# A change to a kernel

A Trainium2 kernel in raw Bass. Each change is traced through the code before it is run; then its result is given, and at the end why.

## The inputs

From the reference program:

~~~python
D_MODEL = 1024
BATCH = 1
SEQ = 512
DEPTH = 1
CHUNK = 64
N_MEM = 256
HEAD_DIM = 64
FOX_HEADS = 8
CHUNK_HEADS = 8
FOX_WIDTH = FOX_HEADS * HEAD_DIM
CHUNK_WIDTH = CHUNK_HEADS * HEAD_DIM
IN_COLS = 3 * FOX_WIDTH + FOX_HEADS + 3 * CHUNK_WIDTH
Q_BLOCK = 128
LEFT_CHUNKS = 8
REL_CLIP = 128
NUM_REL = CHUNK + REL_CLIP
MEM_HEADS = 4
MEM_HEAD_DIM = D_MODEL // MEM_HEADS
D_FF = -(-8 * D_MODEL // 768) * 256
EPS = 1e-6
NEG_INF = -1e30
N_MIXERS = 3
ATTN_GROUPS = ((128, 1), (512, 4), (2048, 16))
ATTN_N_GROUPS = len(ATTN_GROUPS)
ATTN_HEADS_PER_GROUP = 8
ATTN_HEAD_DIM = 64
ATTN_BLOCK = 128
ATTN_GROUP_WIDTH = ATTN_HEADS_PER_GROUP * ATTN_HEAD_DIM
ATTN_IN_WIDTH = ATTN_N_GROUPS * 3 * ATTN_GROUP_WIDTH
CONV_CHANNELS = D_MODEL
CONV_WIDTH = 31
HGRN_EXPAND = 128
HGRN_HEADS = D_MODEL // HGRN_EXPAND
HGRN_KEY_DIM = HGRN_HEADS * HGRN_EXPAND
HGRN_HEAD_V = D_MODEL // HGRN_HEADS
HGRN_VALUE_DIM = HGRN_HEADS * HGRN_HEAD_V
HGRN_CHUNK = 64
FFN_HIDDEN = 2816
def setup_inputs(seed=0):
    out = dict(first_inputs(seed))
    for name, value in second_inputs(seed + 1).items():
        if name != "x":
            out[name + "_2"] = value
    return out
def setup_inputs(seed=0):
    import zlib
    import numpy as np
    out = dict(_drawn_inputs(seed))
    spreads = {}
    factors = {'mixer_norm_2': 8.0,
     'ffn_norm_2': 6.859,
     'attn_q_gain_2': 8.0,
     'attn_k_gain_2': 8.0,
     'ffn_conv_b_2': 7.098}
    for name, (base, spread) in spreads.items():
        noise = np.random.default_rng([zlib.crc32(name.encode()), seed]).standard_normal(out[name].shape)
        drawn = base * np.exp(spread * noise) if base else spread * noise
        out[name] = __import__('jax').numpy.asarray(drawn.astype(out[name].dtype))
    for name, factor in factors.items():
        out[name] = (out[name] * factor).astype(out[name].dtype)
    return out
~~~

## The kernel

This version passes the check below. Parts that the changes do not touch are left out, as marked.

~~~python
import concourse.bass as bass
from concourse import mybir
from contextlib import ExitStack
S = 512
D = 1024
KT = D // 128
N_MEM = 256
HEADS = 8
HW = 512
N_REL = 192
D_FF = 2816
FT = D_FF // 128
IN_COLS = 3080
EPS = 1e-6
NEG = -1e30
# ... lines 16 to 24 stand in the diff
    ("ffn_up", 22, 2, 2, "dve"), ("ffn_down", 11, 1, 0, ""),
    ("dil_in", 18, 2, 2, "dve"), ("dil_out", 2, 4, 4, "dve"),
    ("conv_up", 22, 2, 2, "dve"), ("conv_down", 11, 1, 0, ""),
]
class Gemm:
    def __init__(self, name, chunks, signals, tiles, freed_by, chunk0, signal0, freed0):
        self.name, self.chunks, self.signals, self.tiles = name, chunks, signals, tiles
        self.freed_by, self.chunk0, self.signal0, self.freed0 = freed_by, chunk0, signal0, freed0
        self.signal_end = signal0 + chunks * signals
        self.freed_end = freed0 + chunks * tiles
def plan():
    gemms, chunk, signal, freed = {}, 0, 0, {"act": 0, "dve": 0, "": 0}
    for name, n, signals, tiles, by in GEMMS:
        gemms[name] = Gemm(name, n, signals, tiles, by, chunk, signal, freed[by])
        chunk, signal, freed[by] = chunk + n, signal + n * signals, freed[by] + n * tiles
    return gemms, chunk
class Chunk:
    def __init__(self, gemm, i, per, o):
        at = gemm.chunk0 + o
        self.gemm, self.i, self.o, self.slot_o = gemm, i, o, o % 2
        self.c, self.g = i * per + o, i * per + at
        self.slot, self.next_slot = at % 2, (at + 1) % 2
        self.next_loads = i * (per // 2 * 32) + ((at + 1) // 2 * 32 + 32)
        self.before = i * (per * gemm.signals) + (gemm.signal0 + o * gemm.signals)
        self.freed = i * (per * gemm.tiles) + (gemm.freed0 + o * gemm.tiles)
        self.first = isinstance(i, int) and self.g == 0
        self.first_of_gemm = isinstance(i, int) and self.c == 0
        self.second_of_gemm = isinstance(i, int) and self.c == 1
        self.last_of_gemm = isinstance(i, int) and self.c == gemm.chunks - 1
        self.last = self.last_of_gemm and gemm.name == GEMMS[-1][0]
def over_chunks(eng, gemm, body, peel=0, tail=0):
    odd = gemm.chunks % 2
    tail = tail or (odd and gemm.chunks > 1)
    if odd:
        body(Chunk(gemm, 0, 2, 0))
    for t in range(peel):
        for s in range(2):
            body(Chunk(gemm, t, 2, s + odd))
    turns = gemm.chunks // 2 - peel - tail
    if turns > 0:
        with eng.Fori(0, turns) as i:
            for s in range(2):
                body(Chunk(gemm, i, 2, s + odd + 2 * peel))
    for t in range(tail):
        for s in range(2):
            body(Chunk(gemm, turns + peel + t, 2, s + odd))
def pool_splits(ch):
    return ch.gemm.name == "dil_in" or (
        ch.gemm.name in ("mem_q", "ffn_up", "conv_up") and (ch.first_of_gemm or ch.second_of_gemm))
def two_blocks_kernel(nc, A, out):
    F, R = mybir.dt.float32, mybir.dt.float32r
    ALU, ACT, AX = mybir.AluOpType, mybir.ActivationFunctionType, mybir.AxisListType
    ds = bass.ds
    G, TOTAL = plan()
# ... lines 79 to 103 left out
    with ctx:
        def sb(name, shape, dt=F):
            return ctx.enter_context(nc.sbuf_tensor(name, shape, dt))
        def sem(name):
            return ctx.enter_context(nc.semaphore(name))
# ... lines 109 to 111 left out
        a_hi = sb("a_hi", [128, KT, S], R)
        a_lo = sb("a_lo", [128, KT, S], R)
        x_t = sb("x_t", [128, KT, S])
        arena = sb("arena", [128, 21504])
        work = sb("work", [128, 3072])
        masks = sb("masks", [128, 896], R)
        ident = sb("ident", [128, 128])
# ... lines 119 to 121 left out
        ones = sb("ones", [128, 128])
        mean_head = sb("mean_head", [128, 128])
        std = sb("std", [128, S])
# ... lines 125 to 127 left out
        rstd = sb("rstd", [128, S])
        mix_gain = sb("mix_gain", [128, KT])
        vec = sb("vec", [128, 3 * 128])
        gate_bias = sb("gate_bias", [8, 1])
        eps = sb("eps", [128, 1])
        x_sq = sb("x_sq", [128, 4])
        x_std = sb("x_std", [128, 4])
        x_rstd = sb("x_rstd", [128, 4])
# ... lines 136 to 152 left out
        ps = ctx.enter_context(nc.psum_tensor("ps", [128, 8, 512], F))
        rel_dram = nc.dram_tensor("rel_dram", [HEADS, 640], F, kind="Internal").ap()
        def region(start, *shape):
            n = 1
            for d in shape:
                n *= d
            ap = arena[:, start:start + n]
            if len(shape) == 2:
                ap = ap.rearrange("p (a b) -> p a b", b=shape[1])
            return ap
        def slots(start, n, width):
            return work[:, start:start + n * width].rearrange("p (a b) -> p a b", b=width)
        def flat(start, n):
            return arena[:, ds(start, n)]
        def pair_of_hidden(c):
            return flat(c * (2 * S), 2 * S).rearrange("p (a n) -> p a n", a=2)
        QK_1, V_1, REL, HEADS_1, Y_1, MEM_K, MEM_V, MEM_Q, V_2 = (
            0, 8192, 12288, 16384, 4096, 0, 2048, 8192, 12288)
        v_1 = region(8192, 8, HW)
        rel = region(12288, HEADS, S)
        rel_rows = arena[0:HEADS, 12288:12288 + 640]
        rel_back = region(16384, HEADS, S)
        rel_pad = region(0, 2, S)
        causal_made = region(20864, 128)
# ... lines 177 to 183 stand in the diff
        mem_v = region(2048, 2, D)
        mem_q_pad = region(12288, 4, S)
        hidden = region(0, FT, S)
        y_ffn = region(12288, KT, S)
        gate_act = region(16384, 2, S)
        conv = region(17408, 4, S)
        up = region(19456, 4, S)
        v_2 = region(12288, 12, HW)
# ... lines 192 to 194 left out
        decay = masks[:, 0:512]
# ... lines 196 to 203 left out
        square_sum = slots(4 * S, 1, S)[:, 0, :]
        diagonal = slots(5 * S, 1, S)[:, 0, :]
        eps_mean = square_sum
        x_squares = {"mem_pre": y_1, "ffn_pre": y_1, "mixer_2": y_ffn, "ffn_2": y_ffn}
        vec_rows = region(20480, 3, 128)
        raw_loaded = [sem("raw_loaded_0"), sem("raw_loaded_1")]
        weights_hi = sem("weights_hi")
        weights_split = sem("weights_split")
        tile_done = sem("tile_done")
# ... lines 213 to 220 stand in the diff
        out_stored = sem("out_stored")
        const_step, const_ready, mask_step, mask_ready = (
            sem("const_step"), sem("const_ready"), sem("mask_step"), sem("mask_ready"))
        vec_cleared, vec_turned, vec_ready = sem("vec_cleared"), sem("vec_turned"), sem("vec_ready")
        gate_step, decay_ready = sem("gate_step"), sem("decay_ready")
        rel_row, rel_ready, rel_padded = sem("rel_row"), sem("rel_ready"), sem("rel_padded")
        bias_open = sem("bias_open")
        scores_done, max_done, probs_done, turned, turned_read, values_done, recip_done, heads_done = (
            sem(n) for n in ("scores_done", "max_done", "probs_done", "turned", "turned_read",
                             "values_done", "recip_done", "heads_done"))
        q_padded = sem("q_padded")
        packed_hi, packed_lo = sem("packed_hi"), sem("packed_lo")
        pad_cleared, pad_1_cleared, pad_2_cleared = sem("pad_cleared"), sem("pad_1_cleared"), sem("pad_2_cleared")
        row_step, heads_scaled = sem("row_step"), sem("heads_scaled")
        silu_done, gate_scaled, up_scaled = sem("silu_done"), sem("gate_scaled"), sem("up_scaled")
        rows_free = {n: sem(f"rows_free_{n}") for n in ("ffn_up", "conv_up")}
        x_added = {n: sem(f"x_added_{n}") for n in ("mix_post", "mem_post", "ffn_post")}
        hidden_written, hidden_hi, hidden_split = sem("hidden_written"), sem("hidden_hi"), sem("hidden_split")
# ... lines 239 to 245 left out
        x_block2, x_final = sem("x_block2"), sem("x_final")
        freed_down, down_done = sem("freed_down"), [sem("down_done_1"), sem("down_done_2")]
        out_turned, out_copied = sem("out_turned"), sem("out_copied")
        class Norm:
            def __init__(self, n, more):
                self.sq, self.added, self.sum, self.std, self.inverse, self.spread = (
                    sem(f"{n}_{s}") for s in ("sq", "added", "sum", "std", "inverse", "spread"))
                self.value, self.rstd, self.hi, self.ready = (
                    sem(f"{n}_{s}") if s in more else None for s in ("value", "rstd", "hi", "ready"))
        norms = {n: Norm(n, ("value",)) for n in ("mix_post", "mem_post", "ffn_post")}
        norms.update({n: Norm(n, ("rstd", "hi", "ready")) for n in ("mem_pre", "ffn_pre", "mixer_2", "ffn_2")})
        class Turn:
            def __init__(self, turned, hi, read, before):
                self.turned, self.hi, self.read, self.before = turned, hi, read, before
        turns = {n: Turn(*(sem(f"{n}_{s}") for s in ("turned", "hi", "read")), 0) for n in ("x", "xs", "mem", "mix")}
        mix = turns["mix"]
        turns["memo"] = Turn(mix.turned, mix.hi, mix.read, KT)
        turns["dil"] = Turn(mix.turned, mix.hi, mix.read, 2 * KT)
# ... lines 264 to 269 stand in the diff
        def in_order_of(name, tile):
            return tile.rearrange("p (j r) -> p j r", r=4) if name == "mixer_2" else tile
        def vcol(name, k):
            return vec[:, ds(k + VEC[name], 1)]
        class Units:
# ... lines 275 to 289 left out
            def turned(self, u):
# ... lines 291 to 439 left out
        def _(sp):
# ... lines 441 to 459 left out
            def load_vectors():
# ... lines 461 to 472 left out
                for name, key in (("q_gain", "attn_q_gain_2"), ("k_gain", "attn_k_gain_2")):
                    for half in range(2):
                        at = VEC[name]
# ... lines 476 to 495 left out
        def _(pool):
            pool.memset(ident[:, :], 0.0).then_inc(const_step, 1)
            pool.memset(causal_made, 0.0).then_inc(const_step, 1)
            pool.memset(sel_col[:, :], 0.0).then_inc(const_step, 1)
            pool.memset(ones[:, :], 1.0).then_inc(const_ready, 1)
            for n in ("mix_post", "mem_post", "ffn_post"):
                pool.sem_inc(norms[n].added, CREDIT)
            pool.memset(decay.bitcast(F), 0.0).then_inc(const_ready, 1)
            pool.wait_ge(const_step, 3)
            pool.affine_select(out=ident[:, :], in_=ident[:, :], compare_op=ALU.not_equal, fill=1.0,
                               base=0, pattern=[[-1, 128]], channel_multiplier=1).then_inc(const_ready, 1)
            pool.affine_select(out=causal_made, in_=causal_made, compare_op=ALU.is_ge, fill=NEG,
                               base=0, pattern=[[-1, 128]], channel_multiplier=1).then_inc(const_ready, 1)
            pool.affine_select(out=sel_col[:, :], in_=sel_col[:, :], compare_op=ALU.not_equal, fill=-1.0,
                               base=0, pattern=[[-1, HEADS]], channel_multiplier=1).then_inc(const_step, 1)
            pool.wait_ge(const_step, 4)
            pool.affine_select(out=sel_col[:, :], in_=sel_col[:, :], compare_op=ALU.not_equal, fill=-1.0,
                               base=-32, pattern=[[-1, HEADS]], channel_multiplier=1).then_inc(const_ready, 1)
# ... lines 514 to 520 stand in the diff
            pool.tensor_copy(rel, rel_back[:, :, ::-1]).then_inc(rel_row, 1)
            pool.wait_ge(rel_row, 3)
            pool.memset(rel[0:64, :, S - 64:S], NEG).then_inc(rel_ready, 1)
            pool.wait_ge(rel_ready, 1)
            for b in range(2):
# ... lines 526 to 558 left out
            def split_lo(ch):
                pool.wait_ge(weights_split, ch.g + (1 + CREDIT))
                pool.wait_ge(weights_hi, ch.g + 2)
                pool.tensor_tensor(w_lo[:, ch.next_slot, :], raw[:, ch.next_slot, :],
                                   w_hi[:, ch.next_slot, :].bitcast(F), ALU.subtract).then_inc(weights_split, 1)
# ... lines 564 to 606 left out
        def _(act):
            def split_hi(ch):
                act.wait_ge(raw_loaded[ch.next_slot], ch.next_loads)
                if not ch.first:
                    act.wait_ge(tile_done, ch.before)
                act.activation(w_hi[:, ch.next_slot, :], raw[:, ch.next_slot, :], ACT.Copy).then_inc(weights_hi, 1)
            def load_root(n):
                act.activation(ahead_of_root[:, n:n + 1], eps[:, :], ACT.Sqrt)
# ... lines 615 to 636 left out
            def turned_hi(turn, tiles, gain, columns):
                for f in range(tiles):
                    act.wait_ge(turn.turned, turn.before + f + 1)
                    act.activation(columns(a_hi, f), ps[:, 4 + f % 4, :].rearrange("p (r j) -> p r j", r=4),
                                   ACT.Identity, scale=1.0 if gain is None else gain(f)).then_inc(turn.hi, 1)
# ... lines 642 to 644 left out
            def tiles_out(name, write, norm=None, split_ahead=False):
                def body(ch):
                    if not (split_ahead and ch.first_of_gemm) and not (split_ahead == 2 and ch.second_of_gemm):
                        split_hi(ch)
                    for j in range(2):
                        act.wait_ge(tile_done, ch.before + (j + 1))
                        if norm is not None:
                            tile = 2 * ch.c + j
                            act.wait_ge(norm.added, tile + (CREDIT - 3))
                            act.activation(squares[:, 2 * ch.o + j, :], ps[:, 2 * ch.o + j, :], ACT.Square)\
                               .then_inc(norm.sq, 1)
                        write(ch, j, ps[:, (ch.o * 2 + j) % 4, :]).then_inc(freed["act"], 1)
                over_chunks(act, G[name], body, peel=int(bool(split_ahead)))
            def feature_tiles(dst, first=0, tokens=S):
                return lambda ch, j, src: act.activation(
                    arena[:, ds(ch.c * (2 * tokens) + (dst + (first + j) * tokens), tokens)], src[:, 0:tokens], ACT.Copy)
            def token_tiles_out(name, write, blocks, split_ahead=False):
                def body(ch):
                    if not split_ahead or ch.o >= 2:
                        split_hi(ch)
                    if ch.o % 2:
                        for b in range(blocks):
                            if b % (blocks // 2) == 0:
                                act.wait_ge(tile_done, ch.before + (b // (blocks // 2) + 1))
                            write(ch, b, ps[:, (ch.o // 2 * blocks + b) % 4, :]).then_inc(freed["act"], 1)
                over_chunks(act, G[name], body, peel=int(bool(split_ahead)))
            def exps(units, p, u):
# ... lines 672 to 681 left out
                act.activation(units.probs(u), units.scores(u), ACT.Exp, bias=neg_max[:, u % 4:u % 4 + 1],
                               accum_out=row_sum[:, u % 4:u % 4 + 1]).then_inc(probs_done, 1)
# ... lines 684 to 690 left out
            def dilated_lead(p, u):
# ... lines 692 to 699 left out
                for a, cols in DILATED.halves(u):
                    last = act.activation(DILATED.probs(u)[:, cols], DILATED.scores(u)[:, cols], ACT.Exp,
                                          bias=stats[:, 0, a, i:i + 1], accum_out=stats[:, 1, a, i:i + 1])
# ... lines 703 to 711 left out
            def dilated_attention():
                load_exp()
                act.wait_ge(pad_2_cleared, 1)
                act.wait_ge(freed["dve"], CREDIT + G["dil_in"].freed0 + 28)
                for half in range(2):
                    DILATED.pad(act, 0, half)
                act.wait_ge(tile_done, G["dil_in"].signal_end - 2)
                for step in range(3):
                    packed[0].hi(act, 0, step)
                act.wait_ge(tile_done, G["dil_in"].signal_end)
                for step in range(3):
                    packed[1].hi(act, 0, step)
                DILATED.pipeline(act, lead=dilated_lead)
                joint_ratio(DILATED.pairs - 1, 1)
            act.sem_inc(freed["act"], CREDIT)
            act.sem_inc(probs_done, CREDIT)
            act.dma_start(mix_gain[:, :], A["g_mix_pre"][0].rearrange("(k p) -> p k", p=128),
# ... lines 729 to 778 stand in the diff
                               scale=vcol("mem_kv_pre", f)).then_inc(turns["mem"].hi, 1)
            attention(FOX)
            attention(CHUNKED)
            tiles_out("mem_k", feature_tiles(MEM_K, tokens=N_MEM))
            split_hi(Chunk(G["mem_v"], 0, 2, 0))
            act.wait_ge(heads_done, CREDIT + 64)
            for b in range(4):
                for half in range(2):
# ... lines 787 to 789 left out
                    act.activation(squares[:, n % 4, :], heads_1[:, b, half * HW:(half + 1) * HW], ACT.Square,
                                   accum_out=row_sq[:, n:n + 1]).then_inc(row_step, 1)
# ... lines 792 to 794 left out
            act.activation(row_std[:, :], row_sq[:, :], ACT.Sqrt, scale=1.0 / HW, bias=eps[:, :]).then_inc(row_step, 1)
# ... lines 796 to 921 left out
        def _(dve):
            def split_lo(ch):
                if pool_splits(ch):
                    return
                if ch.gemm.name in ("mem_q", "ffn_up", "dil_out", "conv_up"):
                    dve.wait_ge(weights_split, ch.g + (1 + CREDIT))
                dve.wait_ge(weights_hi, ch.g + 2)
                dve.tensor_tensor(w_lo[:, ch.next_slot, :], raw[:, ch.next_slot, :],
                                  w_hi[:, ch.next_slot, :].bitcast(F), ALU.subtract).then_inc(weights_split, 1)
# ... lines 931 to 991 left out
            def turned_lo(turn, tiles, gain, columns):
                for f in range(tiles):
                    dve.wait_ge(turn.hi, turn.before + f + 1)
                    src = ps[:, 4 + f % 4, :].rearrange("p (r j) -> p r j", r=4)
                    hi = columns(a_hi, f).bitcast(F)
                    if gain is None:
                        dve.tensor_tensor(columns(a_lo, f), src, hi, ALU.subtract).then_inc(turn.read, 1)
                    else:
                        dve.scalar_tensor_tensor(out=columns(a_lo, f), in0=src, scalar=gain(f), in1=hi,
                                                 op0=ALU.mult, op1=ALU.subtract).then_inc(turn.read, 1)
            def splits(name, split_ahead=False):
                done = lambda ch: (split_ahead and ch.first_of_gemm) or (split_ahead == 2 and ch.second_of_gemm)
                over_chunks(dve, G[name], lambda ch: None if done(ch) else split_lo(ch), peel=int(bool(split_ahead)))
# ... lines 1005 to 1085 left out
            def dilated_attention():
# ... lines 1087 to 1091 left out
                def whole_lo(f):
                    dve.wait_ge(turns["dil"].hi, 2 * KT + f + 1)
                    strided = lambda a: a[:, 4 + f, :].rearrange("p (j r) -> p r j", r=4)
                    dve.tensor_tensor(strided(a_lo), dil_half_1[:, f % 2, :].rearrange("p (r j) -> p r j", r=4),
                                      strided(a_hi).bitcast(F), ALU.subtract).then_inc(turns["dil"].read, 1)
# ... lines 1097 to 1102 left out
            dve.memset(eps[:, :], EPS).then_inc(const_ready, 1)
# ... lines 1104 to 1107 left out
            dve.sem_inc(weights_split, CREDIT)
            dve.sem_inc(freed["dve"], CREDIT)
            dve.sem_inc(hidden_written, CREDIT)
            dve.sem_inc(dil_rstd, CREDIT)
            dve.sem_inc(sum_ready, JOINT)
# ... lines 1113 to 1161 stand in the diff
                dve.tensor_tensor_reduce(out=slots(0, 4, S)[:, n, :], in0=mem_tok[:, n, :], in1=mem_tok[:, n, :],
                                         scale=1.0, scalar=0.0, op0=ALU.mult, op1=ALU.add,
                                         accum_out=mem_sq[:, n:n + 1]).then_inc(mem_step, 1)
            dve.wait_ge(mem_step, 4)
# ... lines 1166 to 1168 left out
            dve.reciprocal(mem_rstd[:, :], mem_std[:, :]).then_inc(mem_step, 1)
            dve.wait_ge(mem_step, 7)
            for n in range(4):
                dve.tensor_scalar(mem_tok[:, n, :], mem_tok[:, n, :], mem_rstd[:, n // 2:n // 2 + 1], None,
                                  ALU.mult).then_inc(mem_scaled, 1)
            splits("chunk_v")
            dve.wait_ge(pad_1_cleared, 1)
            dve.wait_ge(freed["act"], CREDIT + G["fox_qk"].freed_end)
            for half in range(2):
                pad(FOX, 0, half)
            for f in range(KT):
                dve.wait_ge(turns["mem"].hi, f + 1)
                dve.scalar_tensor_tensor(out=a_lo[:, f, 0:N_MEM], in0=ps[:, 4 + f % 4, 0:N_MEM],
                                         scalar=vcol("mem_kv_pre", f), in1=a_hi[:, f, 0:N_MEM].bitcast(F),
                                         op0=ALU.mult, op1=ALU.subtract).then_inc(turns["mem"].read, 1)
            dve.wait_ge(freed["act"], CREDIT + G["chunk_v"].freed_end)
# ... lines 1185 to 1191 left out
            dve.reciprocal(row_rstd[:, :], row_std[:, :]).then_inc(row_step, 1)
# ... lines 1193 to 1319 left out
            def convolved(ch):
# ... lines 1321 to 1330 left out
                for j in range(2):
                    u, src = conv[:, 2 * ch.slot_o + j, :], up[:, 2 * ch.slot_o + j, :]
# ... lines 1333 to 1352 left out
        def _(pe):
            def three(dst, stationary, moving, start, stop, across=False):
                (s_hi, s_lo), (m_hi, m_lo) = stationary, moving
                pe.matmul(dst, s_hi, m_hi, start=start, stop=False, skip_group_check=across)
                pe.matmul(dst, s_hi, m_lo, start=False, stop=False, skip_group_check=across)
                return pe.matmul(dst, s_lo, m_hi, start=False, stop=stop, skip_group_check=across)
            def weights(slot, k_tiles):
                return tuple(w[:, slot, :].rearrange("p (k n) -> p k n", k=k_tiles) for w in (w_hi, w_lo))
            def enter(name, previous):
                if previous and G[previous].freed_by:
                    pe.wait_ge(freed[G[previous].freed_by], CREDIT + G[previous].freed_end)
            def chunk_ready(ch):
                pe.wait_ge(weights_split, ch.g + 1 + CREDIT)
            def feature_chunk(ch, bank0, tokens=S, tiles=2, k_tiles=KT):
                first = KT - k_tiles
                by = ch.gemm.freed_by
                chunk_ready(ch)
# ... lines 1370 to 1375 stand in the diff
                                     (a_hi[:, first + k, 0:tokens], a_lo[:, first + k, 0:tokens]), k == 0, k == k_tiles - 1)
                        if ch.second_of_gemm and ch.gemm.name in deferred and j == 1 and k == 3:
                            spread(norms[deferred[ch.gemm.name]])
                        if ch.last_of_gemm and ch.gemm.name in post_norm and j == 1 and k == 6:
                            summed_but_last(norms[post_norm[ch.gemm.name]])
                    last.then_inc(tile_done, 1)
                    if ch.second_of_gemm and ch.gemm.name in deferred and j == 0:
                        norm = norms[deferred[ch.gemm.name]]
                        pe.wait_ge(norm.added, 1)
                        by_token(square_sum, True, True).then_inc(norm.sum, 1)
            deferred = {"mem_q": "mem_pre", "ffn_up": "ffn_pre", "conv_up": "ffn_2"}
            post_norm = {"mix_out": "mix_post", "mem_o": "mem_post"}
            def closing(ch):
                chunk_ready(ch)
                whi, wlo = weights(ch.slot, KT)
                for k in range(KT):
                    for j in range(2):
                        if k == 0:
                            pe.wait_ge(freed[ch.gemm.freed_by], ch.freed + (j + 1))
                        cols = slice(j * 128, j * 128 + 128)
                        last = three(ps[:, 2 * ch.slot_o + j, :], (whi[:, k, cols], wlo[:, k, cols]),
                                     (a_hi[:, k, :], a_lo[:, k, :]), k == 0, k == KT - 1, across=True)
                        if k == KT - 1:
                            last.then_inc(tile_done, 1)
                    if k == 1:
                        last.then_inc(rows_free[ch.gemm.name], 1)
            def opening(ch, ready, after=None, tiles=2, k_tiles=KT, before=0):
                chunk_ready(ch)
                whi, wlo = weights(ch.slot, k_tiles)
                for k in range(k_tiles):
                    pe.wait_ge(ready, before + k + 1)
                    for j in range(tiles):
                        if k == 0:
                            pe.wait_ge(freed[ch.gemm.freed_by], ch.freed + (j + 1))
                        cols = slice(j * 128, j * 128 + 128)
                        at = KT - k_tiles + k
                        last = three(ps[:, j, :], (whi[:, k, cols], wlo[:, k, cols]), (a_hi[:, at, :], a_lo[:, at, :]),
                                     k == 0, k == k_tiles - 1, across=True)
                        if k == k_tiles - 1:
# ... lines 1415 to 1431 stand in the diff
                whi, wlo = weights(ch.slot, 4)
# ... lines 1433 to 1438 stand in the diff
                        last = three(ps[:, banks[b], :], (a_hi[:, at, tok], a_lo[:, at, tok]), (whi[:, k, :], wlo[:, k, :]),
                                     at == 0, at == KT - 1, across=True)
                    if second and b % (blocks // 2) == blocks // 2 - 1:
                        last.then_inc(tile_done, 1)
                    if between and b == 0:
                        between()
                if not second:
                    last.then_inc(tile_done, 2)
            def token_major(name, previous, blocks=4, peel=0):
                enter(name, previous)
                def body(ch):
                    token_chunk(ch, blocks, [(ch.o // 2 * blocks + b) % 4 for b in range(blocks)],
                                lambda b: ch.freed + (b + 1))
                over_chunks(pe, G[name], body, peel)
            def down(name, previous, base, after=None):
                def body(ch):
                    chunk_ready(ch)
                    pe.wait_ge(hidden_split, ch.c + (base + 1))
                    whi, wlo = weights(ch.slot, 2)
                    done = down_done[int(base > 0)]
                    for j in (4, 5, 6, 7, 0, 1, 2, 3) if ch.first_of_gemm else range(8):
                        if ch.first_of_gemm and j == 0:
                            enter(name, previous)
                        for k in range(2):
                            cols = slice(j * 128, j * 128 + 128)
                            at = 2 * (ch.o % 2) + k
                            last = three(ps[:, j, :], (whi[:, k, cols], wlo[:, k, cols]),
                                         (a_hi[:, at, :], a_lo[:, at, :]), ch.first_of_gemm and k == 0,
                                         k == 1, across=True)
                        if ch.last_of_gemm:
                            last.then_inc(done, 1)
                            if after:
                                after(j)
                    if ch.last_of_gemm:
                        pe.wait_ge(done, 8)
                        pe.sem_inc(tile_done, 1)
                    else:
                        last.then_inc(tile_done, 1)
                over_chunks(pe, G[name], body)
            def by_token(of, first, last, by_residue=False):
                for b in range(4):
                    part = of.rearrange("p (j r) -> p r j", r=4)[:, b, :] if by_residue else of[:, b * 128:(b + 1) * 128]
                    at = pe.matmul(ps[:, 4, b:b + 1], part, ones[:, 0:1],
# ... lines 1482 to 1517 left out
            def turn_probs(units):
                def f(p, u):
# ... lines 1520 to 1527 left out
                    last.then_inc(turned, 1)
# ... lines 1529 to 1537 left out
                                         units.value(p, u, b), start=b == 0, stop=b == blocks - 1)
                    last.then_inc(values_done, 1)
                return f
            def attention(units):
                units.pipeline(pe, lead=lead(units), turn=turn_probs(units), values=values(units))
# ... lines 1543 to 1549 stand in the diff
                for b in range(blocks):
                    last = pe.transpose(ps[:, 4 + f % 4, b * 128:(b + 1) * 128], src(f, b), ident[:, :])
                last.then_inc(t.turned, 1)
            def turning(t, src, tiles=KT):
                for f in range(4):
                    turn_tile(t, f, src)
                def after(k):
# ... lines 1557 to 1590 stand in the diff
            attention(CHUNKED)
            pe.wait_ge(heads_done, CREDIT + 64)
            feature_major("mem_k", "chunk_v", N_MEM)
            token_major("mem_v", "", 2, 1)
            pe.wait_ge(heads_scaled, 8)
            after = turning(turns["mix"], lambda f, b: heads_1[:, b, f * 128:(f + 1) * 128])
            feature_major("mix_out", "", ready=turns["mix"].read, after=after, tail=1, closes=False)
# ... lines 1598 to 1602 left out
            after = turning(turns["memo"], lambda f, b: heads_1[:, b, f * 128:(f + 1) * 128])
# ... lines 1604 to 1618 left out
            def dilated_turn(p, u):
# ... lines 1620 to 1622 left out
                for b in range(DILATED.near(u) // 128, 4):
                    cols = slice(b * 128, b * 128 + 128)
# ... lines 1625 to 1720 left out
~~~

## The check

Each version is built for the chip and then run in the instruction-level simulator with its race detector on. The run must end, and the outputs must be finite and agree with the reference within bounds. A version can fail by a data race, a semaphore race, a deadlock, NaN or inf, wrong values, a read of memory that it has not written, or a refusal by the build. The simulator fills memory that was never written with NaN and refuses most reads of bytes that still belong to an earlier tile.

## Change 1, to the kernel above

~~~diff
--- before.py
+++ after.py
@@ -16,9 +16,9 @@
 CHUNK = 2048
 CREDIT = 4
 GEMMS = [
-    ("forget", 1, 1, 1, "act"),
-    ("fox_qk", 4, 2, 2, "act"), ("fox_v", 2, 2, 2, "act"),
-    ("chunk_qk", 4, 2, 2, "act"), ("chunk_v", 2, 2, 2, "act"),
+    ("forget", 1, 1, 1, "dve"),
+    ("fox_qk", 4, 2, 2, "dve"), ("fox_v", 2, 2, 2, "act"),
+    ("chunk_qk", 4, 2, 2, "dve"), ("chunk_v", 2, 2, 2, "act"),
     ("mem_k", 4, 2, 2, "act"), ("mem_v", 4, 2, 1, "act"),
     ("mix_out", 4, 2, 2, "act"),
     ("mem_q", 4, 2, 2, "dve"), ("mem_o", 4, 2, 2, "act"),
@@ -177,7 +177,7 @@
         heads_1 = region(16384, 4, D)
         q_pad_1 = region(20480, 2, S)
         x_tok = region(16384, 4, D)
-        x_scaled = region(0, 4, D)
+        x_in_squares = region(0, 4, D)
         mem_tok = heads_1[:, :, HW:D]
         y_1 = region(4096, KT, S)
         mem_k = region(0, KT, N_MEM)
@@ -213,8 +213,8 @@
         freed = {"act": sem("freed_by_act"), "dve": sem("freed_by_dve")}
         x_loaded = [sem(f"x_loaded_{b}") for b in range(4)]
         gain_loaded = sem("gain_loaded")
-        x_squared, x_rooted, x_inverted, x_ready = (
-            sem(n) for n in ("x_squared", "x_rooted", "x_inverted", "x_ready"))
+        x_squared, x_rooted, x_inverted, x_spread, x_rstd_out = (
+            sem(n) for n in ("x_squared", "x_rooted", "x_inverted", "x_spread", "x_rstd_out"))
         mem_loaded, vec_loaded, mem_step, mem_scaled = (
             sem(n) for n in ("mem_loaded", "vec_loaded", "mem_step", "mem_scaled"))
         rel_loaded, rel_stored, rel_spread = sem("rel_loaded"), sem("rel_stored"), sem("rel_spread")
@@ -264,6 +264,8 @@
         VEC = {"mix_pre": 0, "mix_post": 8, "mem_pre": 16, "mem_kv_pre": 24, "mem_post": 32, "ffn_pre": 40,
                "ffn_post": 48, "mixer_2": 56, "ffn_2": 64, "fox_out": 72, "chunk_out": 76, "conv_b": 80,
                "tap0": 128, "tap1": 172, "tap2": 256, "q_gain": 300, "k_gain": 303}
+        X_BANK = (4, 0, 1, 2, 5, 6, 7, 4)
+        FORGET_BANK, SPREAD_BANK = 3, 5
         def operand_tile(a, name, k):
             tile = a[:, k, :]
             return tile.rearrange("p (r j) -> p j r", r=4) if name == "mixer_2" else tile
@@ -514,7 +516,8 @@
             pool.wait_ge(rel_row, 2)
             pool.dma_start(rel_dram, rel_rows).then_inc(rel_stored, 16)
             pool.wait_ge(rel_stored, 16)
-            pool.wait_ge(turns["x"].turned, KT)
+            pool.wait_ge(turns["xs"].turned, KT)
+            pool.wait_ge(x_squared, 4)
             pool.dma_start(rel_back, bass.AP(rel_dram.tensor, 0, [[1, 128], [640, HEADS], [1, S]]))\
                 .then_inc(rel_spread, 16)
             pool.wait_ge(rel_spread, 16)
@@ -729,50 +732,61 @@
                           allow_slow_non_contiguous=True).then_inc(gain_loaded, 16)
             act.dma_start(gate_bias[:, :], A["b_fgate"][0].rearrange("(h a) -> h a", a=1),
                           allow_slow_non_contiguous=True).then_inc(gain_loaded, 16)
-            for b in range(4):
-                act.wait_ge(x_squared, b + 1)
-                act.activation(x_std[:, b:b + 1], x_sq[:, b:b + 1], ACT.Sqrt, scale=1.0 / D, bias=eps[:, :])\
-                   .then_inc(x_rooted, 1)
-                act.wait_ge(x_inverted, b + 1)
-                act.activation(x_scaled[:, b, :], x_tok[:, b, :], ACT.Copy, scale=x_rstd[:, b:b + 1]).then_inc(x_ready, 1)
+            act.wait_ge(const_ready, 6)
+            load_root(0)
+            act.wait_ge(x_loaded[1], 16)
+            act.activation(x_in_squares[:, 1, :], x_tok[:, 1, :], ACT.Square, accum_out=x_sq[:, 1:2])\
+               .then_inc(x_squared, 1)
             act.wait_ge(raw_loaded[0], 32)
             act.activation(w_hi[:, 0, 0:HEADS * KT], raw[:, 0, 0:HEADS * KT], ACT.Copy).then_inc(weights_hi, 1)
             straight = lambda a, f: a[:, f, :].rearrange("p (r j) -> p r j", r=4)
+            def x_hi(f):
+                act.wait_ge(turns["xs"].turned, f + 1)
+                act.activation(a_hi[:, f, :], ps[:, X_BANK[f], :], ACT.Identity, scale=mix_gain[:, f:f + 1])\
+                   .then_inc(turns["xs"].hi, 1)
+            def x_out(f):
+                act.activation(x_t[:, f, :], ps[:, X_BANK[f], :], ACT.Copy).then_inc(turns["x"].read, 1)
             act.wait_ge(gain_loaded, 32)
-            turned_hi(turns["xs"], KT, lambda f: mix_gain[:, f:f + 1], straight)
+            x_hi(0)
+            act.wait_ge(x_squared, 4)
+            act.activation(x_std[:, :], x_sq[:, :], ACT.Sqrt, scale=1.0 / D, bias=eps[:, :]).then_inc(x_rooted, 1)
+            x_out(0)
+            for f in range(1, KT):
+                x_hi(f)
             z, e, u_, ln = (work[0:8, a * S:(a + 1) * S] for a in range(4))
             first = Chunk(G["forget"], 0, 2, 0)
             split_hi(first)
+            x_out(3), x_out(4)
             act.wait_ge(tile_done, 1)
             split_hi(Chunk(G["fox_qk"], 0, 2, 0))
-            act.wait_ge(const_ready, 6)
+            for f in (5, 6, 7):
+                x_out(f)
             act.activation(ident_r[:, :], ident[:, :], ACT.Copy).then_inc(decay_ready, 1)
             act.activation(causal, causal_made, ACT.Copy).then_inc(decay_ready, 1)
-            act.activation(z, ps[0:8, 0, :], ACT.Identity, bias=gate_bias[:, :]).then_inc(freed["act"], 1)
-            act.wait_ge(freed["act"], CREDIT + 1)
+            act.wait_ge(x_spread, 1)
+            act.activation(rstd[:, :], ps[:, SPREAD_BANK, :], ACT.Copy).then_inc(x_rstd_out, 1)
+            act.wait_ge(freed["dve"], CREDIT + 1)
+            act.activation(z, z, ACT.Identity, bias=gate_bias[:, :]).then_inc(gate_step, 1)
+            act.wait_ge(gate_step, 1)
             act.activation(e, z, ACT.Abs).then_inc(gate_step, 1)
-            act.wait_ge(gate_step, 1)
+            act.wait_ge(gate_step, 2)
             act.activation(e, e, ACT.Exp, scale=-1.0).then_inc(gate_step, 1)
-            act.wait_ge(gate_step, 3)
+            act.wait_ge(gate_step, 4)
             act.activation(ln, u_, ACT.Ln).then_inc(gate_step, 1)
-            def x_out(tiles):
-                for f in tiles:
-                    act.wait_ge(turns["x"].turned, f + 1)
-                    act.activation(x_t[:, f, :], ps[:, 4 + f % 4, :], ACT.Copy).then_inc(turns["x"].read, 1)
-            x_out(range(4))
-            tiles_out("fox_qk", feature_tiles(QK_1), split_ahead=True)
-            act.wait_ge(gate_step, 12)
+            over_chunks(act, G["fox_qk"], lambda ch: None if ch.first_of_gemm else split_hi(ch), peel=1)
+            act.wait_ge(gate_step, 13)
             act.activation(decay[0:8, :], decay_made, ACT.Copy).then_inc(decay_ready, 1)
-            x_out(range(4, KT))
             act.wait_ge(vec_turned, 1)
             gains = slice(VEC["q_gain"], VEC["k_gain"])
             for cols, scale in ((slice(0, gains.start), 1.0), (slice(gains.stop, 384), 1.0), (gains, 0.125)):
                 act.activation(vec[:, cols], ps[:, 4, cols], ACT.Copy, scale=scale).then_inc(vec_ready, 1)
-            token_tiles_out("fox_v", lambda ch, b, src: act.activation(v_1[:, b, :], src, ACT.Copy), 4)
-            tiles_out("chunk_qk", feature_tiles(QK_1, 8))
+            token_tiles_out("fox_v", lambda ch, b, src: act.activation(v_1[:, b, :], src, ACT.Copy,
+                                                                       scale=x_rstd[:, b:b + 1]), 4)
+            over_chunks(act, G["chunk_qk"], split_hi)
             act.wait_ge(mem_step, 5)
             act.activation(mem_std[:, :], mem_sq[:, 0:2], ACT.Sqrt, scale=1.0 / D, bias=eps[:, :]).then_inc(mem_step, 1)
-            token_tiles_out("chunk_v", lambda ch, b, src: act.activation(v_1[:, 4 + b, :], src, ACT.Copy), 4)
+            token_tiles_out("chunk_v", lambda ch, b, src: act.activation(v_1[:, 4 + b, :], src, ACT.Copy,
+                                                                         scale=x_rstd[:, b:b + 1]), 4)
             for f in range(KT):
                 act.wait_ge(turns["mem"].turned, f + 1)
                 act.activation(a_hi[:, f, 0:N_MEM], ps[:, 4 + f % 4, 0:N_MEM], ACT.Identity,
@@ -1113,49 +1127,74 @@
             dve.sem_inc(joint_out, JOINT)
             for s in (max_done, turned_read, recip_done, heads_done):
                 dve.sem_inc(s, CREDIT)
-            for b in range(4):
+            for b in (0, 2, 3):
                 dve.wait_ge(x_loaded[b], 16)
-                dve.tensor_tensor_reduce(out=work[:, (b % 2) * D:(b % 2 + 1) * D], in0=x_tok[:, b, :], in1=x_tok[:, b, :],
+                dve.tensor_tensor_reduce(out=x_in_squares[:, b, :], in0=x_tok[:, b, :], in1=x_tok[:, b, :],
                                          scale=1.0, scalar=0.0, op0=ALU.mult, op1=ALU.add,
                                          accum_out=x_sq[:, b:b + 1]).then_inc(x_squared, 1)
-                dve.wait_ge(x_rooted, b + 1)
-                dve.reciprocal(x_rstd[:, b:b + 1], x_std[:, b:b + 1]).then_inc(x_inverted, 1)
             dve.wait_ge(weights_hi, 1)
             dve.tensor_tensor(w_lo[:, 0, 0:HEADS * KT], raw[:, 0, 0:HEADS * KT], w_hi[:, 0, 0:HEADS * KT].bitcast(F),
                               ALU.subtract).then_inc(weights_split, 1)
             straight = lambda a, f: a[:, f, :].rearrange("p (r j) -> p r j", r=4)
+            def x_lo(f):
+                dve.wait_ge(turns["xs"].hi, f + 1)
+                dve.scalar_tensor_tensor(out=a_lo[:, f, :], in0=ps[:, X_BANK[f], :], scalar=mix_gain[:, f:f + 1],
+                                         in1=a_hi[:, f, :].bitcast(F), op0=ALU.mult, op1=ALU.subtract)\
+                   .then_inc(turns["xs"].read, 1)
             dve.wait_ge(gain_loaded, 32)
-            turned_lo(turns["xs"], KT, lambda f: mix_gain[:, f:f + 1], straight)
+            for f in range(KT):
+                x_lo(f)
+            for f in (1, 2):
+                dve.tensor_copy(x_t[:, f, :], ps[:, X_BANK[f], :]).then_inc(turns["x"].hi, 1)
             split_lo(Chunk(G["forget"], 0, 2, 0))
+            dve.wait_ge(x_rooted, 1)
+            dve.reciprocal(x_rstd[:, :], x_std[:, :]).then_inc(x_inverted, 1)
+            dve.wait_ge(x_inverted, 1)
+            dve.tensor_tensor(diagonal.rearrange("p (b n) -> p b n", b=4),
+                              ident[:, :].rearrange("p (b n) -> p b n", b=1).to_broadcast([128, 4, 128]),
+                              x_rstd[:, :].rearrange("p (b n) -> p b n", n=1).to_broadcast([128, 4, 128]),
+                              ALU.mult).then_inc(x_inverted, 1)
             split_lo(Chunk(G["fox_qk"], 0, 2, 0))
             z, e, u_, ln = (work[0:8, a * S:(a + 1) * S] for a in range(4))
-            r, w = std[0:8, :], rstd[0:8, :]
-            dve.wait_ge(gate_step, 2)
+            r, w = std[0:8, :], square_sum[0:8, :]
+            dve.wait_ge(tile_done, 1)
+            dve.wait_ge(x_rstd_out, 1)
+            dve.tensor_tensor(z, ps[0:8, FORGET_BANK, :], rstd[0:8, :], ALU.mult).then_inc(freed["dve"], 1)
+            dve.wait_ge(gate_step, 3)
             dve.tensor_scalar(u_, e, 1.0, None, ALU.add).then_inc(gate_step, 1)
-            dve.wait_ge(gate_step, 4)
+            dve.wait_ge(gate_step, 5)
             dve.tensor_scalar(r, u_, -1.0, None, ALU.add).then_inc(gate_step, 1)
-            dve.wait_ge(gate_step, 5)
+            dve.wait_ge(gate_step, 6)
             dve.tensor_tensor(r, e, r, ALU.subtract).then_inc(gate_step, 1)
             dve.reciprocal(w, u_).then_inc(gate_step, 1)
-            dve.wait_ge(gate_step, 7)
+            dve.wait_ge(gate_step, 8)
             dve.tensor_tensor(r, r, w, ALU.mult).then_inc(gate_step, 1)
-            dve.wait_ge(gate_step, 8)
+            dve.wait_ge(gate_step, 9)
             dve.tensor_tensor(r, r, ln, ALU.add).then_inc(gate_step, 1)
-            dve.wait_ge(gate_step, 9)
+            dve.wait_ge(gate_step, 10)
             dve.scalar_tensor_tensor(out=r, in0=z, scalar=0.0, in1=r, op0=ALU.min, op1=ALU.subtract)\
                .then_inc(gate_step, 1)
             dve.memset(w, 1.0).then_inc(gate_step, 1)
-            dve.wait_ge(gate_step, 11)
+            dve.wait_ge(gate_step, 12)
             dve.tensor_tensor_scan(decay_made, w, r, 0.0, ALU.mult, ALU.add).then_inc(gate_step, 1)
             dve.wait_ge(rel_loaded, 16)
             dve.tensor_copy(rel_rows[:, 0:64], rel_rows[:, 64:65].to_broadcast([HEADS, 64])).then_inc(rel_row, 1)
             dve.tensor_copy(rel_rows[:, 256:640], rel_rows[:, 255:256].to_broadcast([HEADS, 384])).then_inc(rel_row, 1)
-            splits("fox_qk", split_ahead=True)
+            def query_keys(name, first, split_ahead=False):
+                def body(ch):
+                    if not (split_ahead and ch.first_of_gemm):
+                        split_lo(ch)
+                    for j in range(2):
+                        dve.wait_ge(tile_done, ch.before + (j + 1))
+                        dve.tensor_tensor(flat(ch.c * (2 * S) + (QK_1 + (first + j) * S), S), ps[:, (ch.o * 2 + j) % 4, :],
+                                          rstd[:, :], ALU.mult).then_inc(freed["dve"], 1)
+                over_chunks(dve, G[name], body, peel=int(split_ahead))
+            query_keys("fox_qk", 0, split_ahead=True)
             dve.wait_ge(decay_ready, 3)
             dve.tensor_tensor(decay[32:40, :], decay_made, decay[0:8, :].bitcast(F), ALU.subtract)\
                .then_inc(decay_ready, 1)
             splits("fox_v")
-            splits("chunk_qk")
+            query_keys("chunk_qk", 8)
             dve.wait_ge(vec_ready, 3)
             dve.wait_ge(mem_loaded, 32)
             for n in range(4):
@@ -1370,6 +1409,8 @@
                 whi, wlo = weights(ch.slot, k_tiles)
                 for j in range(tiles):
                     pe.wait_ge(freed[by], ch.freed + (j + 1))
+                    if ch.gemm.name == "chunk_qk":
+                        bank_left("fox_v", ch, j, 2)
                     cols = slice(j * 128, j * 128 + 128)
                     for k in range(k_tiles):
                         last = three(ps[:, (bank0 + j) % 4, 0:tokens], (whi[:, k, cols], wlo[:, k, cols]),
@@ -1415,17 +1456,44 @@
                             last.then_inc(tile_done, 1)
                     if after:
                         after(k)
+            def bank_left(name, ch, tile, tiles):
+                at = ch.o * tiles + tile
+                if isinstance(ch.i, int) and ch.i == 0 and at < 4:
+                    pe.wait_ge(freed[G[name].freed_by], CREDIT + G[name].freed_end - 3 + at)
+            def fox_opening(ch):
+                whi, wlo = weights(ch.slot, KT)
+                pe.wait_ge(weights_hi, ch.g + 1)
+                for j in range(2):
+                    pe.wait_ge(freed["dve"], ch.freed + (j + 1))
+                    pe.wait_ge(turns["x"].hi, j + 1)
+                    cols = slice(j * 128, j * 128 + 128)
+                    for k in range(KT):
+                        pe.matmul(ps[:, j, :], whi[:, k, cols], a_hi[:, k, :], start=k == 0, stop=False)
+                        pe.matmul(ps[:, j, :], whi[:, k, cols], a_lo[:, k, :], start=False, stop=False)
+                    if j == 0:
+                        chunk_ready(ch)
+                    for k in range(KT):
+                        last = pe.matmul(ps[:, j, :], wlo[:, k, cols], a_hi[:, k, :], start=False, stop=k == KT - 1)
+                    last.then_inc(tile_done, 1)
+                    if j == 0:
+                        pe.wait_ge(x_inverted, 2)
+                        pe.wait_ge(turns["x"].read, 3)
+                        pe.matmul(ps[:, SPREAD_BANK, :], ones[:, :], diagonal, start=True, stop=True).then_inc(x_spread, 1)
             def feature_major(name, previous, tokens=S, tiles=2, k_tiles=KT, ready=None, after=None, tail=0,
-                              closes=True, before=0):
+                              closes=True, before=0, peel=0):
                 enter(name, previous)
                 def body(ch):
                     if ch.first_of_gemm and ready is not None:
                         opening(ch, ready, after, tiles, k_tiles, before)
+                    elif ch.first_of_gemm and name == "fox_qk":
+                        fox_opening(ch)
                     elif ch.last_of_gemm and tail and closes:
                         closing(ch)
                     else:
+                        if ch.second_of_gemm and name == "fox_qk":
+                            pe.wait_ge(turns["x"].read, 2)
                         feature_chunk(ch, ch.o * tiles, tokens, tiles, k_tiles)
-                over_chunks(pe, G[name], body, int(ready is not None), tail)
+                over_chunks(pe, G[name], body, peel or int(ready is not None), tail)
             def token_chunk(ch, blocks, banks, freed_tiles, between=None):
                 second = ch.o % 2
                 chunk_ready(ch)
@@ -1433,6 +1501,8 @@
                 for b in range(blocks):
                     if not second:
                         pe.wait_ge(freed[ch.gemm.freed_by], freed_tiles(b))
+                        if ch.gemm.name in ("fox_v", "chunk_v"):
+                            bank_left({"fox_v": "fox_qk", "chunk_v": "chunk_qk"}[ch.gemm.name], ch, b, 1)
                     tok = slice(b * 128, b * 128 + 128)
                     for k in range(4):
                         at = 4 * second + k
@@ -1543,7 +1613,6 @@
             for s in (scores_done, turned, values_done, dil_mean):
                 pe.sem_inc(s, CREDIT)
             pe.wait_ge(const_ready, 6)
-            pe.wait_ge(x_ready, 4)
             def turn_tile(t, f, src, blocks=4):
                 if f >= 4:
                     pe.wait_ge(t.read, t.before + f - 3)
@@ -1557,34 +1626,46 @@
                     if k + 4 < tiles:
                         turn_tile(t, k + 4, src)
                 return after
-            after = turning(turns["xs"], lambda f, b: x_scaled[:, b, f * 128:(f + 1) * 128])
+            def unused(n):
+                for _ in range(n):
+                    pe.matmul(ps[:, FORGET_BANK, :], decay[:, 0:128], decay, start=True, stop=True, skip_group_check=True)
+            def x_turned(f, b):
+                return pe.transpose(ps[:, X_BANK[f], b * 128:(b + 1) * 128], x_tok[:, b, f * 128:(f + 1) * 128], ident[:, :])
+            unused(6)
+            for b in range(4):
+                pe.wait_ge(x_loaded[b], 16)
+                for f in range(KT - 1):
+                    last = x_turned(f, b)
+                    if b == 3:
+                        last.then_inc(turns["xs"].turned, 1)
+                unused(3)
             first = Chunk(G["forget"], 0, 2, 0)
             chunk_ready(first)
             whi, wlo = (w[:, 0, 0:HEADS * KT].rearrange("p (k n) -> p k n", k=KT) for w in (w_hi, w_lo))
             for k in range(KT):
                 pe.wait_ge(turns["xs"].read, k + 1)
-                last = three(ps[0:HEADS, 0, :], (whi[:, k, :], wlo[:, k, :]), (a_hi[:, k, :], a_lo[:, k, :]),
+                last = three(ps[0:HEADS, FORGET_BANK, :], (whi[:, k, :], wlo[:, k, :]), (a_hi[:, k, :], a_lo[:, k, :]),
                              k == 0, k == KT - 1, across=True)
                 if k == KT - 1:
                     last.then_inc(tile_done, 1)
-                after(k)
-            x_src = lambda f, b: x_tok[:, b, f * 128:(f + 1) * 128]
-            for f in range(4):
-                turn_tile(turns["x"], f, x_src)
-            feature_major("fox_qk", "forget")
-            for f in range(4, KT):
-                turn_tile(turns["x"], f, x_src)
+                if k == 1:
+                    pe.wait_ge(turns["x"].read, 1)
+                    for b in range(4):
+                        last = x_turned(KT - 1, b)
+                    last.then_inc(turns["xs"].turned, 1)
+            feature_major("fox_qk", "", peel=1)
             pe.wait_ge(vec_loaded, 18 * 16)
-            pe.wait_ge(turns["x"].read, 5)
+            pe.wait_ge(turns["x"].read, 6)
             for t in range(3):
                 last = pe.transpose(ps[:, 4, t * 128:(t + 1) * 128], vec_rows[:, t, :], ident[:, :])
             last.then_inc(vec_turned, 1)
-            token_major("fox_v", "")
-            feature_major("chunk_qk", "")
-            token_major("chunk_v", "")
+            token_major("fox_v", "", peel=1)
+            feature_major("chunk_qk", "", peel=1)
+            token_major("chunk_v", "", peel=1)
             pe.wait_ge(mem_scaled, 4)
             turn(turns["mem"], KT, lambda f, b: mem_tok[:, 2 * b + f // 4, f % 4 * 128:(f % 4 + 1) * 128], 2)
             enter("", "chunk_v")
+            enter("", "chunk_qk")
             pe.wait_ge(decay_ready, 4)
             pe.wait_ge(turns["mem"].read, 6)
             attention(FOX)
~~~

### Trace

1. Hunks in order.
- GEMMS: `forget`, `fox_qk` and `chunk_qk` move from "act" to "dve", so `freed0`/`freed_end` on both counters are renumbered.
- `x_scaled` becomes `x_in_squares`, arena 0..4095.
- Semaphores: `x_ready` goes, `x_spread` and `x_rstd_out` come.
- New `X_BANK`, `FORGET_BANK` 3, `SPREAD_BANK` 5.
- Pool waits `turns["xs"].turned` 8 and `x_squared` 4 before writing `rel_back`.
- ACT: squares block 1, one Sqrt, `x_hi`/`x_out`, copies rstd, scales only the V tiles, and no longer evacuates query/key tiles.
- DVE: squares 0, 2, 3, `x_lo`, copies of x_t 1 and 2, `diagonal`, gate values, `query_keys`.
- PE: `bank_left`, `fox_opening`, peels, the transposes of unscaled x, `unused`, and one more `enter`.

2. Renumbering. On "dve": forget 0..1, fox_qk 1..9, chunk_qk 9..17. On "act": fox_v 0..4, chunk_v 4..8, and mem_k starts at 8. CREDIT is 4 on both counters.

3. Are x_tok readers finished before `rel_back` (same arena 16384..20479)? PE increments `turned` 7 times at b == 3 and once for tile 7, giving 8. `x_squared` 4 covers one ACT and three DVE squares. `pool.wait_ge(x_squared, 4)` closes this.

4. Bank 4 is written for f = 0 and again for f = 7. Tile 7 is transposed after `xs.read` 2 and `x.read` 1. ACT's `x_out(0)` stands before `x_hi(1)`, so no cycle arises. ACT's wait on `x_squared` 4 needs only loads and DVE's opening squares. Tile 0 has been read by `x_hi`, `x_lo` and `x_out`, so the overwrite is ordered.
Can ACT's `x_out(0)` overlap DVE's `x_lo(0)` on bank 4? Both follow `x_hi(0)` and nothing orders them. The Trainium skill's PSUM page counts two engines reading one bank and quadrant together as a collision. Both are reads, so no bytes race; whether the detector reports it is not shown. It stays a possible fault.

5. Banks under fox_qk. Chunk 0 writes banks 0 and 1 after `turns["x"].hi` 1 and 2, the DVE copies of tiles 1 and 2. Chunk 1 writes bank 2 after `x.read` 2, which is `x_out(3)`. It writes bank 3 after freed dve >= 1+2+2 = 5, which is CREDIT plus the forget tile. Chunk 2, bank 0, waits for 6, the first query tile. The spread writes bank 5 after `x.read` 3, `x_out(4)`. The vec turn into bank 4 waits for `x.read` 6, all of ACT's copies. These are ordered.

6. Spread value: `diagonal` holds ident[p,n]*x_rstd[p,b]; a product with ones puts the rstd of token b*128+n on all partitions. It occupies work 2560..3071, and z, e, u_, ln occupy 0..2047. w is now work 2048..2559. No overlap among them; where `decay_made` lies is left out.

7. gate_step: bias 1, Abs 2, Exp 3; DVE waits 3, u_ gives 4; ACT waits 4, Ln gives 5. DVE then goes 6, 7, 8 (wait 8), 9, 10, 11, 12 (wait 12), scan 13. ACT waits 13. The numbers agree.

8. Cycle check around forget. ACT splits fox chunk 1's weights after `tile_done` 1, which needs `xs.read` 8, supplied by x_lo(7). DVE's z waits for `x_rstd_out`, which needs the spread. The spread needs `chunk_ready` at weights_split 6, given by DVE's `split_lo` of forget before that point, and `x_inverted` 2, also earlier. It runs on. In query_keys chunk 1, weights_hi 4 comes from ACT after tile_done 3, fox chunk 0. That holds too.

9. `bank_left`: fox_v waits on dve for 4+9-3+at = 10..13, the last four query/key tiles. chunk_qk waits on act for 4+4-3+at = 5..8, the four fox_v tiles. chunk_v waits on dve for 18..21. All are reached by the preceding evacuations, with PE issuing those tiles first.

10. Which unchanged waits name a moved GEMM? After `splits("chunk_v")` the DVE still has `dve.wait_ge(freed["act"], CREDIT + G["fox_qk"].freed_end)`, then `pad(FOX, 0, half)`. The diff does not touch it. `freed_end` of fox_qk is now 9 in the dve numbering, so the wait asks for freed act >= 13.
Count what ACT provides: 4 credits from `act.sem_inc(freed["act"], CREDIT)`. The former `z` increment is removed, and so are the `tiles_out` calls for fox_qk and chunk_qk. fox_v adds 4 and chunk_v adds 4, so the total is 12. A later line, `CREDIT + G["chunk_v"].freed_end`, is also 12, which confirms the count. The old kernel passed 13 easily, with 25 tiles by then plus credit.

11. Can the thirteenth increment arrive from mem_k? ACT reaches `tiles_out("mem_k", ...)` only after its mem turn loop, `attention(FOX)` and `attention(CHUNKED)`. In the mem turn loop, f = 4 waits for `turns["mem"].turned` 5. PE's `turn` for f >= 4 first waits for `t.read` >= 1. `turns["mem"].read` is incremented only in the DVE loop after the stuck wait. So DVE waits for ACT, ACT for PE, PE for DVE. The credit cannot help, because 12 is one below 13. Pieces of the attention are left out, but ACT and PE stop before reaching them.

12. Does something certain come earlier? x_in_squares is overwritten by query_keys after DVE's wait on `x_rooted`, which follows all four squares. `x_tok` and `decay` are read by PE after their loads and `const_ready` 6. `enter("", "chunk_qk")` asks dve for 21 and gets it. No certain failure precedes.

13. Weighing: the unordered read pair on bank 4 is possible only as a detector report. The stale wait for 13 on a counter that stops at 12 holds on every schedule. The forecast is a hang in the DVE queue before the fox padding, with PE and ACT stuck in the mem turn.

Verdict before the run: it deadlocks (chance of passing: 3 in 100).

### Result

The version failed with a data race.

~~~text
PsumBankConflict: PSUM bank conflict (core 0): DVE READ(ps) and the earlier Activation READ(ps) both use PSUM bank 4, partitions 0-31, and nothing orders them: the earlier instruction is Activation instruction #8 and engine DVE is only synchronized with Activation instructions through #6.
Prior Instruction I-1204 : ACT Activation out=[dt.float32@x_t_set:[[4096, 128], [1, 512]]] in=[dt.float32@ps_set+2048:[[4096, 128], [1, 512]], 0, 1, 0] func=ActivationFunctionType.Copy  update:S[x_read]++1
Current Instruction I-2933 : DVE TensorScalarPtr wait:S[xs_hi]>=1 out=[dt.float32r@a_lo_set:[[4096, 128], [1, 512]]] in=[dt.float32@ps_set+2048:[[4096, 128], [1, 512]], dt.float32@mix_gain_set:[[8, 128], [1, 1]], dt.float32@a_hi_set:[[4096, 128], [1, 512]]] op0=AluOpType.mult reverse0=False op1=AluOpType.subtract reverse1=False apply_transpose=False is_tensor_scalar_addr=False is_scalar_tensor_tensor=True is_tensor_tensor_scan=False negate_second_output=False  update:S[xs_read]++1
~~~

## Trying a fix

Step 4's suspicion is the fault: ACT's I-1204 is `x_out(0)`, DVE's I-2933 `x_lo(0)`, unordered on bank 4. `x_out(3)` and `x_out(4)` repeat it. `x_out` must wait for its tile's `xs.read`. Step 10's stale wait needs the dve counter.

~~~diff
--- before.py
+++ after.py
@@ -746,4 +746,5 @@
                    .then_inc(turns["xs"].hi, 1)
             def x_out(f):
+                act.wait_ge(turns["xs"].read, f + 1)
                 act.activation(x_t[:, f, :], ps[:, X_BANK[f], :], ACT.Copy).then_inc(turns["x"].read, 1)
             act.wait_ge(gain_loaded, 32)
@@ -1213,5 +1214,5 @@
             splits("chunk_v")
             dve.wait_ge(pad_1_cleared, 1)
-            dve.wait_ge(freed["act"], CREDIT + G["fox_qk"].freed_end)
+            dve.wait_ge(freed["dve"], CREDIT + G["fox_qk"].freed_end)
             for half in range(2):
                 pad(FOX, 0, half)
~~~

Each `x_out(f)` now follows `x_lo(f)`. `x_lo(0)` needs only `x_hi(0)`, already issued, and `x_hi(7)` precedes `x_out(3)`, so no cycle arises. The padding waits for 13 on the dve counter, which reaches 21 by then; the chunked tiles are ordered through `bank_left` and the act wait for 12. The remaining risk is a left-out wait that still names a moved counter or `turns["x"].turned`, which nothing printed now increments. Chance of passing: 77 in 100.

The patched version passed the check.

The pass confirms the patched program as a whole, in the simulator and not on a chip. It does not prove the wait for 13 alone, since no run reached that hang by itself. The added wait is real order and a cure, redundant only for `x_out(5)` to `x_out(7)`. It also puts `x_hi(1)` behind `x_lo(0)`, since `x_out(0)` stands before `x_hi(1)` on ACT.

## Why change 1 failed

The rule is in the Trainium skill's PSUM page: two engines on one bank and quadrant at once collide, reads against reads included. Before the change the unscaled tiles had their own transposes, read by `x_out` on ACT alone, and `turned_lo` waited for `turned_hi` on the scaled ones.

A chip could be harmed too, whenever the two reads overlap in time. The page reports an error status and mostly wrong data for colliding readers.

The trace in hindsight. Step 4 reached the exact pair, then wrote "Both are reads, so no bytes race; whether the detector reports it is not shown". That let it rank as "a possible fault". The PSUM page cited there counts read against read as a collision, and no schedule supplies the missing wait. Step 12's "No certain failure precedes" and step 13's ranking are therefore false: the pair stands near the start, long before the fox padding. Step 13's "possible only as a detector report" is false too, since colliding reads harm a chip, and so is its forecast of a hang as the way this version fails.

Step 5's "These are ordered" covers only PE's overwrites. `x_out(3)` and `x_out(4)` run before ACT's `wait_ge(tile_done, 1)`, so in the failing version nothing ordered them against `x_lo(3)` on bank 2 and `x_lo(4)` on bank 5. The run stopped before reporting either.

The hang of steps 10 and 11 recounts correctly, 12 increments against a wait for 13, but the conflict stopped the version first. The patched version does not have it, as it waits on `freed["dve"]`.

To carry over. When a change lets two engines access the same PSUM bank and quadrant, reads against reads and different bytes included, look for an order between each such pair, through one semaphore or a chain of them, and treat a missing order as a bank conflict as definite as a write race, ranked by where it occurs.
